# A change to a kernel

A Trainium2 kernel in Tile. Each change is traced through the code before it is run; then its result is given, and at the end why.

## The inputs

From the reference program:

~~~python
D_MODEL = 1024
BATCH = 1
SEQ = 256
DEPTH = 1
HEAD_DIM = 64
MOBA_HEADS = 8
DSA_HEADS = 8
N_HEADS = MOBA_HEADS + DSA_HEADS
MIX_WIDTH = N_HEADS * HEAD_DIM
MOBA_WIDTH = MOBA_HEADS * HEAD_DIM
DSA_WIDTH = DSA_HEADS * HEAD_DIM
MOBA_BLOCK = 256
MOBA_TOPK = 3
IDX_HEADS = 4
IDX_DIM = 64
DSA_TOPK_MAX = 256
N_BUCKETS = 32
MAX_DISTANCE = 4096
PEER_HEADS = 8
PEER_NKEYS = 128
PEER_EXPERTS = PEER_NKEYS * PEER_NKEYS
PEER_DKEY = 256
PEER_TOPK = 16
Q_CHUNK = 128
T_CHUNK = 128
EPS = 1e-6
PROJ_SIZES = (MOBA_WIDTH, MOBA_WIDTH, MOBA_WIDTH, DSA_WIDTH, DSA_WIDTH, DSA_WIDTH,
              IDX_HEADS * IDX_DIM, IDX_DIM, IDX_HEADS)
PROJ_WIDTH = 3 * MOBA_WIDTH + 3 * DSA_WIDTH + IDX_HEADS * IDX_DIM + IDX_DIM + IDX_HEADS
DEPTH_2 = 2
N_MIXERS = 2
ROPE_THETA = 10000.0
NORM_EPS = 1e-6
Q_BLOCK = 128
NSA_Q_HEADS = D_MODEL // HEAD_DIM
NSA_KV_HEADS = 4
NSA_GROUP = NSA_Q_HEADS // NSA_KV_HEADS
CMP_BLOCK = 32
CMP_STRIDE = 16
CMP_HIDDEN = 4 * HEAD_DIM
SEL_BLOCK = 64
def setup_inputs(seed=0):
    out = dict(first_inputs(seed))
    for name, value in second_inputs(seed + 1).items():
        if name != "x":
            out[name + "_2"] = value
    return out
def setup_inputs(seed=0):
    import zlib
    import numpy as np
    out = dict(_drawn_inputs(seed))
    spreads = {}
    factors = {'norm_attn': 7.068,
     'norm_ffn': 6.368,
     'norm_final': 7.559,
     'nsa_phi_b1_2': 44.17,
     'nsa_phi_b2_2': 41.144,
     'swa_sinks_2': 12.721,
     'ada_b_2': 3.611,
     'norm_g_2': 2.931,
     'nsa_cmp_pe_2': 4.271}
    for name, (base, spread) in spreads.items():
        noise = np.random.default_rng([zlib.crc32(name.encode()), seed]).standard_normal(out[name].shape)
        drawn = base * np.exp(spread * noise) if base else spread * noise
        out[name] = __import__('jax').numpy.asarray(drawn.astype(out[name].dtype))
    for name, factor in factors.items():
        out[name] = (out[name] * factor).astype(out[name].dtype)
    return out
~~~

## The kernel

This version passes the check below. Parts that the changes do not touch are left out, as marked.

~~~python
from collections import deque
import numpy as np
import concourse.bass as bass
from concourse import mybir
from concourse._compat import with_exitstack
F32 = mybir.dt.float32
F32R = mybir.dt.float32r
BF = mybir.dt.bfloat16
I32 = mybir.dt.int32
U32 = mybir.dt.uint32
AF = mybir.ActivationFunctionType
OP = mybir.AluOpType
AX = mybir.AxisListType.X
T, KC = 256, 8
BIG, HUGE, EPS = 1e30, 3e38, 1e-6
NE = 128
LN_EXP = "natural_log_exp_and_others"
RAW = 3
N1 = 48
# ... lines 20 to 24 left out
    at, n = {}, 0
    for name, w in spec:
        at[name] = (n, n + w)
# ... lines 28 to 34 left out
def two_blocks_kernel(ctx, tc, cst, prm, x_in, pos_in, ada1, ada2, win_f, win_v, wout1, wq, subk, pu, pv,
                      nin_f, nin_v, phi1, phi2, nout, sin_f, sout, mup, mdown, out, dump=None):
    nc = tc.nc
    PE, ACT, DVE, POOL, SP = nc.tensor, nc.scalar, nc.vector, nc.gpsimd, nc.sync
    perm = ctx.enter_context(tc.tile_pool(name="perm", bufs=1))
    ring = ctx.enter_context(tc.tile_pool(name="ring", bufs=1))
    psum = ctx.enter_context(tc.tile_pool(name="psum", bufs=1, space=bass.MemoryType.PSUM))
# ... lines 42 to 46 left out
    hhi = perm.tile([128, KC, T], F32R, name="hhi")
    hlo = perm.tile([128, KC, T], F32R, name="hlo")
# ... lines 49 to 54 left out
    mods = perm.tile([128, 3, 48], F32, name="mods")
    aux = perm.tile([128, 64], F32, name="aux")
    eps = perm.tile([128, 1], F32, name="eps")
    prmt = perm.tile([128, P_N], F32, name="prmt")
    pick4 = perm.tile([128, 4], F32, name="pick4")
    rows = perm.tile([128, 512], F32, name="rows")
    wraw = perm.tile([128, RAW, 1024], F32, name="wraw")
    ident, ones_m = cres[:, 0:128], cres[:, 128:256]
# ... lines 63 to 71 left out
    class Arena:
        def __init__(self, start=0, end=NE * T):
            self.at, self.end = start, end
        def __call__(self, *shape):
            n = int(np.prod(shape))
            n += n % 2
            v = big[:, self.at:self.at + n]
            self.at += n
            assert self.at <= self.end, self.at
            return view(v[:, :int(np.prod(shape))], *shape)
        def many(self, count, *shape):
            return [self(*shape) for _ in range(count)]
    def ff(v):
        return v.bitcast(F32)
    def flat(v):
        return v.rearrange("p a b -> p (a b)")
# ... lines 88 to 96 stand in the diff
        def __call__(self):
            self.i += 1
            return self.v[(self.i - 1) % len(self.v)]
    def bank(tag):
        return psum.tile([128, 512], F32, name=f"ps_{tag}", tag=tag, bufs=1 if tag in "yz" else 2)
    bg, credit = deque(), [0.0]
    def later(cost, fn):
        bg.append((cost, fn))
    def tick(us):
        credit[0] = min(credit[0] + us, us)
        while bg and credit[0] > 0:
            cost, fn = bg.popleft()
            credit[0] -= cost
            fn()
    def drain(left=0):
        while len(bg) > left:
            bg.popleft()[1]()
    fills = deque()
    def fill(n=1):
        for _ in range(n):
            if fills:
                fills.popleft()()
# ... lines 119 to 131 stand in the diff
    fw, vw = blocks(win_f), blocks(win_v)
    plan = fw[0:3] + vw[0:4] + fw[3:11] + vw[4:8] + fw[11:]
    plan += blocks(wout1) + blocks(wq)
    bu, bv = blocks(pu), blocks(pv)
    plan += bu[:N1]
# ... lines 137 to 145 stand in the diff
            self.loaded = self.done = self.used = 0
            self.parts = {}
        def load(self):
            while self.loaded < len(plan):
                i = self.loaded - RAW
                if i >= 0 and (self.used <= i if isinstance(plan[i], tuple) else self.done <= i):
                    return
                src = plan[self.loaded]
                SP.dma_start(wraw[:, self.loaded % RAW], src[1] if isinstance(src, tuple) else src)
                self.loaded += 1
        def split(self, upto):
            while self.done < min(upto, len(plan)):
# ... lines 158 to 163 left out
                else:
                    hi = ring.tile([128, 1024], F32R, name="whi", tag="whi", bufs=3)
                    lo = ring.tile([128, 1024], F32R, name="wlo", tag="wlo", bufs=3)
                    ACT.activation(hi, w, AF.Copy)
                    DVE.tensor_tensor(lo, w, ff(hi), op=OP.subtract)
# ... lines 169 to 177 stand in the diff
    def lin(ps):
        w = []
        def part(q):
            if q == 0:
                w.extend(ws.get())
            hi, lo = w
            for k in (2 * q, 2 * q + 1):
                c = slice(k * 128, (k + 1) * 128)
                PE.matmul(ps(), hi[:, c], hhi[:, k], start=(k == 0), stop=False)
                PE.matmul(ps(), hi[:, c], hlo[:, k], start=False, stop=False)
                PE.matmul(ps(), lo[:, c], hhi[:, k], start=False, stop=(k == KC - 1))
        return [lambda q=q: part(q) for q in range(4)]
    def lin_pair_q(done, n=2):
        b = []
        def ps(i):
            if not b:
                b.append(bank("mm"))
            return b[0][:, i * T:(i + 1) * T]
        for i in range(n):
# ... lines 197 to 216 stand in the diff
            tick(us)
        return b
    def lin_tok_q(dst):
        b = []
        def part(g):
            if g == 0:
                b.extend(bank("mm") for _ in range(2))
            hi, lo = ws.get()
# ... lines 225 to 234 left out
        fills.extend([lambda g=g: part(g) for g in range(4)])
# ... lines 236 to 240 left out
    class Acc:
        def __init__(self):
            self.b = [bank("a"), bank("a"), bank("y"), bank("z")]
        def out(self, d):
            return self.b[d // 2][:, (d % 2) * T:(d % 2 + 1) * T]
        def add(self, ah, al, first, last):
            hi, lo = ws.get()
            for d in range(8):
                c, o = slice(d * 128, (d + 1) * 128), self.out(d)
                PE.matmul(o, hi[:, c], ah, start=first and d % 2 == 0, stop=False, skip_group_check=True)
                PE.matmul(o, hi[:, c], al, start=False, stop=False, skip_group_check=True)
                PE.matmul(o, lo[:, c], ah, start=False, stop=last, skip_group_check=True)
    split_i = [0]
    def split_act(a):
        i = split_i[0] % 2
        split_i[0] += 1
        ACT.activation(ahi[:, i], a, AF.Copy)
        DVE.tensor_tensor(alo[:, i], a, ff(ahi[:, i]), op=OP.subtract)
        return ahi[:, i], alo[:, i]
    class Ada:
        def __init__(self, l, s, cnd, bias, src=None, slots=None, ahead=4, on=SP):
# ... lines 262 to 284 stand in the diff
            ACT.activation(rows, self.ps, AF.Copy)
        def turn(self):
            ps = bank("s")
            for a in range(4):
                PE.matmul(ps[:, 0:16].rearrange("p (c a) -> p a c", a=4)[:, a], rows[:, a * 128:(a + 1) * 128],
# ... lines 290 to 307 stand in the diff
            for c in range(4):
                PE.matmul(ps[32 * c:32 * c + 32], ones_m[:, 0:32], self.acc[:, c * 512:(c + 1) * 512],
                          start=True, stop=True, skip_group_check=True)
            ACT.activation(rows, ps, AF.Copy, scale=1024.0)
    class Norm:
        def __init__(self, ar):
            self.sq = Ring(ar.many(4, T))
# ... lines 315 to 328 stand in the diff
            DVE.scalar_tensor_tensor(dst, t, 1.5, dst, op0=OP.add, op1=OP.mult)
    def make_h(nrm, r, b):
        t = [nrm.sq(), None]
        DVE.tensor_tensor(t[0], y[:, 0], r, op=OP.mult)
        for k in range(KC):
            if k + 1 < KC:
                t[(k + 1) % 2] = nrm.sq()
                DVE.tensor_tensor(t[(k + 1) % 2], y[:, k + 1], r, op=OP.mult)
            u, c = t[k % 2], b[:, k:k + 1]
            ACT.activation(hhi[:, k], u, AF.Identity, bias=c)
            DVE.scalar_tensor_tensor(hlo[:, k], u, c, ff(hhi[:, k]), op0=OP.add, op1=OP.subtract)
    def scale1p(dst, m, g):
        DVE.scalar_tensor_tensor(dst, m, 1.0, g, op0=OP.add, op1=OP.mult)
    class Attn:
        def __init__(self, ar):
            self.p, self.pt, self.st = Ring(ar.many(3, 2, 384)), Ring(ar.many(2, 2, 384)), Ring(ar.many(4, 16))
            self.j1 = self.j2 = None
            self.direct, self.kept = False, 0
        def scores(self, j):
            a, b = j["s"] = bank("s"), bank("s")
            PE.matmul(a[:, 0:256], j["q"][:, 0:128], j["kz"][:, :, 0:128], start=True, stop=True)
            PE.matmul(b, j["q"][:, 128:256], flat(j["kz"]), start=True, stop=True)
# ... lines 351 to 357 stand in the diff
                for i in range(2):
                    DVE.tensor_tensor_reduce(p[:, e, QT[i]], nb[e][i], ps[e][i], 1.0, init, OP.add, OP.min,
# ... lines 360 to 387 left out
        def evac(self, j, e):
# ... lines 389 to 392 left out
        def pv(self, j):
# ... lines 394 to 402 left out
            if j["last"]:
                k = j["m"]
                if self.direct:
                    ACT.activation(hhi[:, k], yb[:, 0:T], AF.Copy)
                    DVE.tensor_tensor(hlo[:, k], yb[:, 0:T], ff(hhi[:, k]), op=OP.subtract)
                if dump or not self.direct:
                    ACT.activation(y[:, k], yb[:, 0:T], AF.Copy)
                    self.kept = k + 1
# ... lines 411 to 421 stand in the diff
                self.soft(j)
            elif self.j1:
# ... lines 424 to 433 stand in the diff
    def split_y(k):
        ACT.activation(hhi[:, k], y[:, k], AF.Copy)
        DVE.tensor_tensor(hlo[:, k], y[:, k], ff(hhi[:, k]), op=OP.subtract)
    QT = (slice(0, 128), slice(128, 384))
# ... lines 438 to 441 left out
    cond, mul, iwt, m8, mulp = (aux[:, a:b] for a, b in ((0, 16), (16, 24), (24, 32), (32, 40), (40, 48)))
    ACT.activation(cond, prmt[:, 0:16], AF.Silu)
    ACT.preload_act_table_set(LN_EXP)
    ar = Arena()
    nrm = Norm(ar)
# ... lines 447 to 460 stand in the diff
        POOL.memset(nbr[:, T:384], BIG)
        nbd = dram.tile([16, 384], F32, name="nbd")
        POOL.dma_start(nbd, nbr)
        da = nbd[:]
        return da
    def bias_skew(da):
        SP.dma_start(skew, bass.AP(tensor=da.tensor, offset=da.offset, ap=[[1, 128], [384, 16], [1, T]]))
    def bias_flip(h):
        b = bank("a")
        PE.matmul(b, flip, flat(skew[:, h:h + 2]), start=True, stop=True)
        ACT.activation(flat(nb[:, h:h + 2]), b, AF.Copy)
    nrm.start("mm")
    for k in range(KC):
        nrm.add(x[:, k], k)
# ... lines 475 to 488 stand in the diff
        ACT.activation(hhi[:, k], y[:, k], AF.Identity, bias=mods[:, 0, c], scale=mul[:, c])
        DVE.tensor_scalar(y[:, k], y[:, k], mul[:, c], mods[:, 0, c], op0=OP.mult, op1=OP.add)
        DVE.tensor_tensor(hlo[:, k], y[:, k], ff(hhi[:, k]), op=OP.subtract)
    iq, ik, ikz, rel = ar(2, T), ar(T), ar(2, T), ar(2, 2 * T)
    wk, selp = ar.many(2, 384), ar(384)
    POOL.memset(ikz, 0.0)
    ACT.activation(flat(iq), lin_pair(outer=True), AF.Copy)
# ... lines 496 to 498 left out
    sq = nrm.sq()
# ... lines 500 to 523 left out
    def idx_round(tt, i):
        o, src, dst = QT[tt], wk[i % 2], wk[(i + 1) % 2]
        DVE.max(m8, src[:, o])
        DVE.match_replace(dst[:, o], m8, src[:, o], -HUGE)
        if i == 7:
            DVE.tensor_scalar(selp[:, o], dst[:, o], -2e38, BIG, op0=OP.is_gt, op1=OP.mult)
    for tt in range(2):
        idx_scores(tt)
# ... lines 532 to 543 stand in the diff
        ACT.activation(q, b[:, T:2 * T], AF.Copy, scale=-0.125)
        for e in range(2):
# ... lines 546 to 613 stand in the diff
    make_h(nrm, rv, mods[:, 0, 24:32])
    ar = Arena(N1 * T)
    sk, io = ar(16, 128), ar(128)
# ... lines 617 to 623 stand in the diff
    c2_ring, eq, sel, den = Ring(ar.many(2, NCAND)), ar.many(2, 128, 16), ar(2, 2, 128), ar(2, 2, 8)
    def top16(src, tmp, val, ind):
        DVE.max(val[:, 0:8], src)
        DVE.max_index(ind[:, 0:8], val[:, 0:8], src)
# ... lines 628 to 630 left out
    def lists(h, s):
        def one(tt, p):
            top16(s[:, 2 * tt + p], s2_ring(), top[:, tt, h, p], idx[:, tt, h, p])
        for tt in range(2):
            for p in range(2):
                later(1.15, lambda tt=tt, p=p: one(tt, p))
    def scores_of(h, qt):
        b = view(bank("a"), 4, 128)
# ... lines 639 to 645 stand in the diff
    prev = None
    for h in range(8):
        b = lin_pair(outer=(h == 0))
        qt = qt_ring()
# ... lines 650 to 715 left out
        later(2.0, lambda tt=tt: candidates(tt))
        for h in range(8):
            later(0.85, lambda tt=tt, h=h: best(tt, h))
        later(0.3, lambda tt=tt: softmax_a(tt))
    for tt in range(2):
        later(0.5, lambda tt=tt: softmax_b(tt))
# ... lines 722 to 725 left out
        later(0.3, lambda tt=tt: turn(tt))
    def up_block(us=0):
        b = bank("mm")[:, 0:T]
        for i, f in enumerate(lin(lambda: b)):
            f()
            if us:
                tick(us / 4)
        return b
    for i in range(N1):
        ACT.activation(act[:, i], up_block(1.45), AF.Gelu)
    drain()
# ... lines 737 to 758 left out
    adas = deque(f for l in range(1) for s in range(3)
                 for f in Ada(1 + l, s, cond[:, 8:16], P("b_ada2", 48 * l + 16 * s, 16)).steps())
    prev = None
    for t0 in range(0, T, 4):
        cur = gate_group(t0)
# ... lines 764 to 770 stand in the diff
        adas.popleft()()
    if dump:
        dump("gact", act[:, 0:N1])
    tmp_ring = Ring([yf[:, 0:T], yf[:, T:2 * T]])
    ar = Arena(16 * T)
    nrm = Norm(ar)
    rv = ar(T)
    cos, sin, rot, ang, kk = ar(T), ar(T), ar(128), ar(T), ar(T)
    cm, invc, valid, ncmp = ar(T), ar(1), ar(1), ar(30)
    base = ar.at
    p1, p2, posi = [ar(16, 256), ar(16, 256)], [ar(2, 64), ar(2, 64)], ar(T).bitcast(I32)
    base_nsa = ar.at
    accs, slots = Arena(0, 16 * T).many(2, 2048), Ring(Arena(16 * T).many(4, 1024))
# ... lines 784 to 795 stand in the diff
        magic = 12582912.0
        DVE.tensor_scalar(kk, ang, 1 / two_pi, magic, op0=OP.mult, op1=OP.add)
        DVE.tensor_scalar(kk, kk, magic, None, op0=OP.subtract)
# ... lines 799 to 802 left out
            DVE.scalar_tensor_tensor(ang, kk, -c, ang, op0=OP.mult, op1=OP.add)
    def rope_tables_2():
# ... lines 805 to 831 stand in the diff
        if i in once:
# ... lines 833 to 849 stand in the diff
        dump("sin", sin)
    def scales(l, i):
        scale1p(mulp, mods[:, 1 + l, 16 + 24 * i:24 + 24 * i], ng(l, 2 * i + 1))
# ... lines 853 to 855 left out
    def post_norm(last=False):
# ... lines 857 to 861 left out
        for k in range(KC):
# ... lines 863 to 866 left out
            if last:
                if k % 2:
                    SP.dma_start(out[:, k - 1:k + 1], x[:, k - 1:k + 1])
# ... lines 870 to 915 stand in the diff
            DVE.tensor_tensor(v, b, sin, op=OP.mult)
            if isinstance(dst, tuple):
                for e in range(2):
                    r = slice(e * 64, e * 64 + 64)
                    DVE.tensor_tensor(dst[e][r], u[r], v[r], op=OP.add)
            else:
                DVE.tensor_tensor(dst, u, v, op=OP.add)
# ... lines 923 to 929 stand in the diff
        DVE.tensor_scalar(gf, gf, 1.0, None, op0=OP.add)
        b = bank("a")
        for tt in range(2):
            PE.transpose(b[:, tt * 48:tt * 48 + 48], gf[0:48, tt * 128:tt * 128 + 128], ident[0:48, 0:48])
        DVE.reciprocal(gt.rearrange("p t a b -> p (t a b)"), b[:, 0:96])
        DVE.tensor_scalar(gt[:, 0, 0], gt[:, 0, 0], valid, None, op0=OP.mult)
    raw, x2 = Ring(ar.many(3, 2, T)), [ar(5, T), ar(5, T)]
    ropd = ar(2, T)
    ksz, kwz, vt, qr = ar(2, 2, T), ar(2, 2, T), ar(2, 512), ar(8, T)
# ... lines 939 to 946 left out
    def to_blocks(i, r):
        for c in range(2):
            for e in range(2):
                src = r[e * 64:e * 64 + 64, c]
# ... lines 951 to 973 left out
    def token_v():
        b = view(bank("a"), 4, 128)
        for g in range(4):
            for s in range(2):
                o = 64 * s + 32 * (g % 2)
                for c in range(2):
                    PE.matmul(b[o:o + 15, g, 0:64], hid[:, 1, c, g * 15:g * 15 + 15], p2[1][:, c],
                              start=(c == 0), stop=(c == 1))
                DVE.tensor_tensor(vbd[o:o + 15, g // 2, s, (g % 2) * 64:(g % 2) * 64 + 64], b[o:o + 15, g, 0:64],
                                  P("b2v")[o:o + 15], op=OP.add)
    def evac_raw(b, scale=1.0):
# ... lines 985 to 990 stand in the diff
    r = evac_raw(lin_pair(us=2.2))
    drain()
    to_blocks(1, r)
    to_blocks(0, ropd)
    for dst in (ksz, kwz):
        r = evac_raw(lin_pair(us=2.2))
# ... lines 997 to 1017 stand in the diff
                          start=True, stop=True)
        for tt in range(2):
            DVE.tensor_tensor(dd[:, tt], b[:, tt], ncmp[:, tt * 15:tt * 15 + 15].unsqueeze(1).to_broadcast([128, 4, 15]),
# ... lines 1021 to 1025 left out
        DVE.tensor_reduce(nm, dd, axis=AX, op=OP.min)
        DVE.tensor_tensor(df, df, per_head(nm), op=OP.subtract)
        ACT.activation(dd, dd, AF.Exp, scale=-1.0)
        DVE.tensor_reduce(dn, dd, axis=AX, op=OP.add)
        DVE.reciprocal(sc, dn)
# ... lines 1031 to 1037 stand in the diff
    at = Attn(Arena(0, 16 * T))
    cm_nb = [(cm[:, 128:T], cm)] * 2
    def nsa_jobs(m):
        yb, c = [], m // 4
        def pre(b):
            PE.matmul(b[:, 0:T], vbd[:, c, m % 2], pct[:, m // 2], start=True, stop=False, skip_group_check=True)
        r = []
        for br, kz in ((1, ksz), (2, kwz)):
            o = (br - 1) * 256 + c * 128
            j = dict(q=qr[:, m], kz=kz[:, c], nb=cm_nb, m=m, y=yb, first=(br == 1), last=(br == 2),
                     v=[[vt[:, i, o + e * 64:o + e * 64 + 64] for i in range(2)] for e in range(2)],
                     gate=gt[:, :, br, 2 * m:2 * m + 2].rearrange("p t e -> p e t"))
            if br == 1:
# ... lines 1051 to 1084 stand in the diff
    if dump:
        dump("x3", x)
    ar = Arena(base)
    rope = make_rope(ar)
# ... lines 1089 to 1092 left out
    raw, kz, vt, qr = Ring(ar.many(3, 2, T)), ar(2, T), ar(2, 128), ar(8, T)
# ... lines 1094 to 1102 left out
    at = Attn(ar)
    sw_nb = [(sw[:, 128:T], sw)] * 2
    def swa_job(m):
        return dict(q=qr[:, m], kz=kz, nb=sw_nb, m=m, y=[], first=True, last=True,
                    v=[[vt[:, i, e * 64:e * 64 + 64] for i in range(2)] for e in range(2)],
                    neg_sink=[nsink[:, 2 * m + e:2 * m + e + 1] for e in range(2)],
                    sink=[P("sinks", 2 * m + e, 1) for e in range(2)])
    lin_pair_q(evac_q(0))
# ... lines 1111 to 1131 stand in the diff
def _constants():
    f = np.float32
# ... lines 1134 to 1163 left out
    oh = np.zeros((32, 256), f)
    oh[bucket, np.arange(256)] = -1
# ... lines 1166 to 1209 left out
    gate = nin[:, 2560:2608].reshape(1024, 16, 3)[:, nslot].transpose(0, 2, 1).reshape(1024, 48)
    gate = np.concatenate([gate, np.zeros((1024, 80), f)], 1)
    kd = lambda n: nin[:, 1024 + 256 * n:1280 + 256 * n]
    swi = i["swa_w_in_2"][0]
    phi1 = i["nsa_phi_w1_2"][0].reshape(2, 16, 128, 256).transpose(0, 2, 1, 3)
    phi2 = i["nsa_phi_w2_2"][0].reshape(2, 2, 128, 64).transpose(0, 2, 1, 3)
# ... lines 1216 to 1239 left out
def kernel(**inputs):
# ... lines 1241 to 1245 left out
    for name, a in _layout(inputs).items():
        arrays[f"{name}_dram"] = a = np.ascontiguousarray(a)
        args.append(nc.dram_tensor(f"{name}_dram", a.shape, mybir.dt.from_np(a.dtype), kind="ExternalInput").ap())
# ... lines 1249 to 1254 left out
~~~

## The check

Each version is built for the chip and then run in the instruction-level simulator with its race detector on. The run must end, and the outputs must be finite and agree with the reference within bounds. A version can fail by a data race, a semaphore race, a deadlock, NaN or inf, wrong values, a read of memory that it has not written, or a refusal by the build. The simulator fills memory that was never written with NaN and refuses most reads of bytes that still belong to an earlier tile. Tile gives a tile its slot at its first write; tiles of one tag take their slots in the order in which the code first writes them, while other ready work may be reordered; a deadlock over slots is found when the kernel is built.

## Change 1, to the kernel above

~~~diff
--- before.py
+++ after.py
@@ -88,9 +88,9 @@
     def P(name, lo=0, n=None):
         a, b = PC[name]
         return prmt[:, a + lo:b if n is None else a + lo + n]
-    def const(dst, name, rows=128):
+    def const(dst, name, rows=128, on=SP):
         a, b = CC[name]
-        SP.dma_start(dst, cst[0:rows, a:b])
+        on.dma_start(dst, cst[0:rows, a:b])
     class Ring:
         def __init__(self, views):
             self.v, self.i = list(views), 0
@@ -119,13 +119,17 @@
     def flush():
         while fills:
             fills.popleft()()
+    def warm(n):
+        b = bank("s")
+        for _ in range(n):
+            PE.matmul(b[:, 0:128], ident, ident, start=True, stop=True)
     def blocks(ap):
         return [ap[i] for i in range(ap.shape[0])]
     def mlp_plan(l):
         u, d = blocks(mup[l]), blocks(mdown[l])
-        r = [u[0]]
+        r = u[0:2]
         for i in range(32):
-            r += u[i + 1:i + 2] + [d[i]]
+            r += u[i + 2:i + 3] + [d[i]]
         return r
     def ada_plan(ap, s):
         return [("raw", ap[s, i]) for i in range(16)]
@@ -137,9 +141,9 @@
     for i in range(3):
         plan += ada_plan(ada2[0], i)
     for i in range(NE):
-        plan += [bv[i]] + bu[N1 + i:N1 + i + 1]
+        plan += bu[N1 + i:N1 + i + 1] + [bv[i]]
     fw, vw = blocks(nin_f), blocks(nin_v)
-    plan += fw[0:9] + vw + fw[9:17] + blocks(nout) + mlp_plan(0)
+    plan += fw[0:11] + vw + fw[11:17] + blocks(nout) + mlp_plan(0)
     plan += blocks(sin_f) + blocks(sout) + mlp_plan(1)
     class Stream:
         def __init__(self):
@@ -169,9 +173,9 @@
                     self.parts[self.done] = (hi, lo)
                 self.done += 1
             self.load()
-        def get(self, raw=False):
+        def get(self, raw=False, ahead=3):
             assert raw == isinstance(plan[self.used], tuple), self.used
-            self.split(self.used + 3)
+            self.split(self.used + ahead)
             self.used += 1
             return self.parts.pop(self.used - 1)
     ws = Stream()
@@ -197,20 +201,25 @@
             fills.extend(lin(lambda i=i: ps(i)))
         last = fills.pop()
         fills.append(lambda: (last(), done(b[0])))
+    def lin_outer(n=2):
+        b, w = bank("mm"), []
+        def part(k):
+            if k == 0:
+                w.extend(ws.get(ahead=3 - i) for i in range(n))
+            for i, (hi, lo) in enumerate(w):
+                o, c = b[:, i * T:(i + 1) * T], slice(k * 128, (k + 1) * 128)
+                PE.matmul(o, hi[:, c], hhi[:, k], start=(k == 0 and i == 0), stop=False, skip_group_check=True)
+                PE.matmul(o, hi[:, c], hlo[:, k], start=False, stop=False, skip_group_check=True)
+                PE.matmul(o, lo[:, c], hhi[:, k], start=False, stop=(k == KC - 1), skip_group_check=True)
+        return b, deque((lambda k=k: part(k)) for k in range(KC))
     def lin_pair(n=2, us=1.3, outer=False):
+        if outer:
+            b, parts = lin_outer(n)
+            for f in parts:
+                f()
+                tick(us * n / 8)
+            return b
         b = bank("mm")
-        if outer:
-            w = [ws.get() for _ in range(n)]
-            for k in range(KC):
-                for i, (hi, lo) in enumerate(w):
-                    o, c = b[:, i * T:(i + 1) * T], slice(k * 128, (k + 1) * 128)
-                    last = k == KC - 1
-                    PE.matmul(o, hi[:, c], hhi[:, k], start=(k == 0 and i == 0), stop=False, skip_group_check=True)
-                    PE.matmul(o, hi[:, c], hlo[:, k], start=False, stop=False, skip_group_check=True)
-                    PE.matmul(o, lo[:, c], hhi[:, k], start=False, stop=last, skip_group_check=True)
-                if k % 2:
-                    tick(us * n / 4)
-            return b
         for i in range(n):
             for f in lin(lambda: b[:, i * T:(i + 1) * T]):
                 f()
@@ -262,23 +271,24 @@
             self.m, self.cnd, self.b, self.i = mods[:, l, 16 * s:16 * s + 16], cnd, bias, 0
             self.src, self.slots, self.ahead, self.on, self.w = src, slots, ahead, on, deque()
         def load(self):
-            while len(self.w) < self.ahead and self.i + len(self.w) < 16:
+            n = 16 - 2 * self.i
+            while len(self.w) < min(self.ahead, n):
                 w = self.slots()
-                self.on.dma_start(w, self.src[self.i + len(self.w)])
+                self.on.dma_start(w, self.src[16 - n + len(self.w)])
                 self.w.append(w)
         def get(self):
             if self.slots is None:
-                return ws.get(raw=True)
+                return [ws.get(raw=True, ahead=2 - i) for i in range(2)]
             self.load()
-            return self.w.popleft()
+            return [self.w.popleft() for _ in range(2)]
         def step(self):
-            k, half = divmod(self.i, 2)
-            if self.i == 0:
+            k = self.i
+            if k == 0:
                 self.ps = bank("z")
             w = self.get()
-            for c in range(2):
-                r = (2 * half + c) * 32
-                PE.matmul(self.ps[r:r + 32], self.cnd[:, k:k + 1].to_broadcast([128, 32]), w[:, c * 512:(c + 1) * 512],
+            for c in range(4):
+                PE.matmul(self.ps[32 * c:32 * c + 32], self.cnd[:, k:k + 1].to_broadcast([128, 32]),
+                          w[c // 2][:, (c % 2) * 512:(c % 2 + 1) * 512],
                           start=(k == 0), stop=(k == KC - 1), skip_group_check=True)
             self.i += 1
         def evac(self):
@@ -290,18 +300,19 @@
                           pick4, start=True, stop=True)
             DVE.tensor_tensor(self.m, ps[:, 0:16], self.b, op=OP.add)
         def steps(self):
-            return [self.step] * 16 + [self.evac, self.turn]
+            return [self.step] * KC + [self.evac, self.turn]
     class AdaV(Ada):
         def __init__(self, *args, acc, **kw):
             super().__init__(*args, **kw)
             self.acc = acc
         def step(self):
-            k, half = divmod(self.i, 2)
-            w, a, c = self.get(), self.acc[:, half * 1024:(half + 1) * 1024], self.cnd[:, k:k + 1]
-            if k == 0:
-                DVE.tensor_scalar(a, w, c, None, op0=OP.mult)
-            else:
-                DVE.scalar_tensor_tensor(a, w, c, a, op0=OP.mult, op1=OP.add)
+            k, c = self.i, self.cnd[:, self.i:self.i + 1]
+            for half, w in enumerate(self.get()):
+                a = self.acc[:, half * 1024:(half + 1) * 1024]
+                if k == 0:
+                    DVE.tensor_scalar(a, w, c, None, op0=OP.mult)
+                else:
+                    DVE.scalar_tensor_tensor(a, w, c, a, op0=OP.mult, op1=OP.add)
             self.i += 1
         def evac(self):
             ps = bank("s")
@@ -315,14 +326,18 @@
             self.tmp, self.tmp2 = ar(T), ar(T)
         def start(self, tag="s"):
             self.ps = bank(tag)[:, 0:T]
-        def add(self, src, k, n=KC):
+        def square(self, src):
             s = self.sq()
             ACT.activation(s, src, AF.Square)
+            return s
+        def acc(self, s, k, n=KC):
             PE.matmul(self.ps, ones_m, s, start=(k == 0), stop=(k == n - 1))
-        def finish(self, dst, scale=1.0):
-            v, t = self.tmp, self.tmp2
-            ACT.activation(dst, self.ps, AF.Ln, bias=eps, scale=scale)
-            DVE.tensor_scalar(v, self.ps, scale, EPS, op0=OP.mult, op1=OP.add)
+        def add(self, src, k):
+            self.acc(self.square(src), k)
+        def finish(self, dst, scale=1.0, src=None):
+            v, t, src = self.tmp, self.tmp2, self.ps if src is None else src
+            ACT.activation(dst, src, AF.Ln, bias=eps, scale=scale)
+            DVE.tensor_scalar(v, src, scale, EPS, op0=OP.mult, op1=OP.add)
             ACT.activation(dst, dst, AF.Exp, scale=-0.5)
             DVE.tensor_tensor(t, dst, dst, op=OP.mult)
             DVE.scalar_tensor_tensor(t, t, -0.5, v, op0=OP.mult, op1=OP.mult)
@@ -351,7 +366,7 @@
         def soft(self, j):
             (a, b), p, st = j["s"], self.p(), self.st()
             j["p"], j["st"] = p, st
-            nb = j["nb"]() if callable(j["nb"]) else j["nb"]
+            nb = j["nb"]
             ps = [[a[:, e * 128:(e + 1) * 128], b[:, e * 256:(e + 1) * 256]] for e in range(2)]
             for e in range(2):
                 init = j["neg_sink"][e] if "sink" in j else HUGE
@@ -411,11 +426,17 @@
         def split(self):
             self.direct = True
             for k in range(self.kept):
-                later(0.35, lambda k=k: split_y(k))
-        def push(self, j=None, fills=(2, 2)):
+                split_y(k)
+            self.pre = lin_outer()
+            return self.pre
+        def project(self, n):
+            for _ in range(n):
+                self.pre[1].popleft()()
+        def push(self, j=None, fills=(2, 2), proj=(0, 0)):
             if j:
                 self.scores(j)
             fill(fills[0])
+            self.project(proj[0])
             if self.j1:
                 self.transp(self.j1)
             if j:
@@ -424,10 +445,11 @@
                 self.evac(self.j1, 1)
             if self.j1:
                 self.evac(self.j1, 0)
+            tick(1.2)
+            fill(fills[1])
+            self.project(proj[1])
             if j:
                 self.norm(j)
-            tick(1.0)
-            fill(fills[1])
             if self.j2:
                 self.pv(self.j2)
             self.j1, self.j2 = j, self.j1
@@ -447,14 +469,13 @@
     rv = ar(T)
     nb, cm = ar(16, T), ar(T)
     SP.dma_start(x, x_in)
-    ad = Arena(NE * T - 6144 - 8192)
-    slots = Ring(ad.many(8, 1024))
+    slots = Ring(Arena(NE * T - 6144 - 6144).many(6, 1024))
     tm = Arena(NE * T - 6144)
     oh, nbr, flip, skew = tm(T), tm(384)[0:16], tm(128), tm(16, T)
+    const(oh[0:32], "onehot", 32, ACT)
+    const(flip, "flip", 128, ACT)
+    const(cm, "causal", 128, ACT)
     def bias_rows():
-        const(oh[0:32], "onehot", 32)
-        const(flip, "flip")
-        const(cm, "causal")
         b = bank("s")
         PE.matmul(b[0:16, 0:T], P("relT")[0:32], oh[0:32], start=True, stop=True)
         ACT.activation(nbr[:, 0:T], b[0:16, 0:T], AF.Copy)
@@ -475,14 +496,20 @@
     nrm.finish(rv)
     for k in range(KC):
         DVE.tensor_tensor(y[:, k], x[:, k], rv, op=OP.mult)
-    adas = [Ada(0, s, cond[:, 0:8], P("b_ada", 16 * s, 16), ada1[s], slots, 7) for s in range(3)]
-    for i, f in enumerate(adas[0].steps()):
+    ada = Ada(0, 0, cond[:, 0:8], P("b_ada", 0, 16), ada1[0], slots, 6)
+    da = None
+    for i, f in enumerate(ada.steps()):
         f()
-        if i == 8:
+        if i == 2:
             da = bias_rows()
-        if i == 15:
+            ws.load()
+        if i == 6:
             ws.split(3)
-    adas[1].load()
+    adas, turns = deque(), deque()
+    for s in (1, 2):
+        a = Ada(0, s, cond[:, 0:8], P("b_ada", 16 * s, 16), ada1[s], slots, 4).steps()
+        adas += a[0:KC]
+        turns += a[KC:]
     scale1p(mul, mods[:, 0, 8:16], P("n_attn"))
     for k in range(KC):
         c = slice(k, k + 1)
@@ -532,12 +559,13 @@
         for i in range(8):
             later((0.45, 0.85)[tt], lambda tt=tt, i=i: idx_round(tt, i))
     flush()
-    at = Attn(ar)
+    tm2 = Arena(NE * T - 6144)
+    at = Attn(tm2)
     q_ring, k_ring = Ring(ar.many(2, T)), Ring(ar.many(2, 2, T))
     for v in k_ring.v:
         POOL.memset(v, 0.0)
-    assert ar.at <= NE * T - 6144 - 8192
-    nbs_ring = Ring(Arena(NE * T - 6144).many(2, 2, 384))
+    assert ar.at <= NE * T - 6144 - 6144, ar.at
+    nbs_ring = Ring(tm2.many(2, 2, 384))
     ready = deque()
     def evac_qk(b):
         q, kz = q_ring(), k_ring()
@@ -546,68 +574,86 @@
             r = slice(e * 64, e * 64 + 64)
             ACT.activation(kz[r, e], b[r, 0:T], AF.Copy)
         ready.append((q, kz))
+    nbs = {}
+    def add_selection(p):
+        t = nbs[p] = nbs_ring()
+        for e in range(2):
+            h = 2 * p + e
+            DVE.tensor_tensor(t[:, e, QT[0]], nb[:, h, 128:T], selp[:, QT[0]], op=OP.add)
+            DVE.tensor_tensor(t[:, e, QT[1]], nb[:, h], selp[:, QT[1]], op=OP.add)
     def t5_job(p):
         q, kz = ready.popleft()
         vt = vm if p < 4 else vd
         c = (p % 4) * 128
-        def nbs():
-            r = [(nb[:, 2 * p + e, 128:T], nb[:, 2 * p + e]) for e in range(2)]
-            if p < 4:
-                return r
-            t = nbs_ring()
-            for e in range(2):
-                for i in range(2):
-                    POOL.tensor_tensor(t[:, e, QT[i]], r[e][i], selp[:, QT[i]], op=OP.add)
-            return [(t[:, e, QT[0]], t[:, e, QT[1]]) for e in range(2)]
-        return dict(q=q, kz=kz, nb=nbs, m=p, y=[], first=True, last=True,
+        if p < 4:
+            bias = [(nb[:, 2 * p + e, 128:T], nb[:, 2 * p + e]) for e in range(2)]
+        else:
+            t = nbs[p]
+            bias = [(t[:, e, QT[0]], t[:, e, QT[1]]) for e in range(2)]
+        return dict(q=q, kz=kz, nb=bias, m=p, y=[], first=True, last=True,
                     v=[[vt[:, i, c + e * 64:c + e * 64 + 64] for i in range(2)] for e in range(2)])
+    lin_pair_q(evac_qk)
     lin_pair_q(evac_qk)
     for h in range(0, 16, 2):
         fill()
         bias_flip(h)
-    flush()
+    fill(4)
     for p in range(8):
-        if p == 3:
+        if p == 2:
             lin_tok_q(vd)
-        a = adas[1 + p // 4]
+        if p < 6:
+            lin_pair_q(evac_qk)
+        if p >= 4:
+            drain()
         if p < 7:
-            lin_pair_q(evac_qk)
-            rest = [fills.pop() for _ in range(4)][::-1]
-            fills.extend([a.step, a.step] + rest + [a.step, a.step])
+            rest = [fills.popleft() for _ in range(min(len(fills), 4))]
+            fills.extendleft(rest[::-1] + [adas.popleft() for _ in range(2)])
+            at.push(t5_job(p), (6, 8 if p == 2 else 4))
         else:
-            fills.extend([a.step] * 4)
-        if p % 4 == 3:
-            fills.extend([a.evac, a.turn])
+            at.split()
+            flush()
+            fills.extend(adas)
+            at.push(t5_job(p), (1, 1), proj=(2, 2))
+        if 3 <= p < 7:
+            later(1.1, lambda p=p: add_selection(p + 1))
         if p == 4:
-            drain()
-        n = len(fills)
-        if p == 7:
-            at.split()
-        at.push(t5_job(p), (n // 2, n - n // 2))
-        tick(1.2)
-        flush()
-        tick(1.2)
+            fills.append(turns.popleft())
+            fills.append(turns.popleft())
+        tick(2.4)
+    at.push(proj=(1, 1))
     at.push()
-    at.push()
+    pre = at.pre
     if dump:
         dump("selp", selp)
         dump("y1", y)
     drain()
-    def out_proj(nrm, gate, mul):
+    def proj(nrm, pre, take):
+        pend = []
         for m in range(4):
-            b = lin_pair(outer=(m == 0))
-            for i in range(2):
-                k = 2 * m + i
-                DVE.scalar_tensor_tensor(x[:, k], b[:, i * T:(i + 1) * T], gate[:, k:k + 1], x[:, k],
-                                         op0=OP.mult, op1=OP.add)
-            if m == 0:
+            if m == 0 and pre:
+                b, parts = pre
+                for f in parts:
+                    f()
+            else:
+                b = lin_pair()
+            if m == 1:
                 nrm.start()
-            for i in range(2):
-                k = 2 * m + i
-                nrm.add(x[:, k], k)
-                ACT.activation(y[:, k], x[:, k], AF.Copy, scale=mul[:, k:k + 1])
+            for v, k in pend:
+                nrm.acc(v, k)
+            src = [take(2 * m + i, b[:, i * T:(i + 1) * T]) for i in range(2)]
+            pend = [(nrm.square(src[i]), 2 * m + i) for i in range(2)]
+        warm(4)
+        for v, k in pend:
+            nrm.acc(v, k)
+    def out_1(k, b):
+        DVE.scalar_tensor_tensor(x[:, k], b, mods[:, 0, 16 + k:17 + k], x[:, k], op0=OP.mult, op1=OP.add)
+        ACT.activation(y[:, k], x[:, k], AF.Copy, scale=mul[:, k:k + 1])
+        return x[:, k]
+    while turns:
+        turns.popleft()()
     scale1p(mul, mods[:, 0, 32:40], P("n_ffn"))
-    out_proj(nrm, mods[:, 0, 16:24], mul)
+    proj(nrm, pre, out_1)
+    warm(12)
     nrm.finish(rv)
     if dump:
         dump("x1", x)
@@ -617,7 +663,7 @@
     POOL.dma_start(sk, subk)
     const(io, "iota")
     DVE.tensor_copy(iota, io)
-    qt_ring, s_ring, s2_ring = Ring(ar.many(2, 2, T)), Ring(ar.many(3, 4, 128)), Ring(ar.many(2, 128))
+    qt_ring, s_ring, s2_ring = Ring(ar.many(2, 2, T)), Ring(ar.many(8, 4, 128)), Ring(ar.many(2, 128))
     top, idx, idxf = ar(2, 8, 2, 16), ar(2, 8, 2, 16).bitcast(U32), ar(2, 8, 2, 16)
     cand, gs, pos = ar(2, 8, NCAND), ar(2, 8, 16), ar(2, 8, 16).bitcast(U32)
     pf, ra, rb, step = (ar(2, 8, 16) for _ in range(4))
@@ -639,7 +685,6 @@
         for tt in range(2):
             for p in range(2):
                 PE.matmul(b[:, 2 * tt + p], qt[:, p, tt * 128:tt * 128 + 128], sk[:, 2 * h + p], start=True, stop=True)
-        drain(4)
         s = s_ring()
         ACT.activation(s, b, AF.Copy)
         lists(h, s)
@@ -764,7 +809,7 @@
         if prev:
             gate_apply(*prev)
         prev = cur
-        if adas:
+        if adas and t0 % 8:
             adas.popleft()()
     gate_apply(*prev)
     while adas:
@@ -784,12 +829,13 @@
     assert ar.at < 110 * T
     adas = deque()
     for s in range(3):
-        adas += AdaV(2, s, cond[:, 8:16], P("b_ada2", 48 + 16 * s, 16), ada2[1, s], slots, 2, ACT,
+        adas += AdaV(2, s, cond[:, 8:16], P("b_ada2", 48 + 16 * s, 16), ada2[1, s], slots, 4, SP,
                      acc=accs[s % 2]).steps()
     def rope_tables():
         SP.dma_start(posi, pos_in[0].partition_broadcast(128))
         for dst, name in ((rot, "rot"), (cm, "causal"), (invc, "inv"), (valid, "valid"), (ncmp, "cmp")):
             const(dst, name)
+    def rope_tables_1():
         DVE.tensor_copy(ang, posi)
         DVE.tensor_scalar(ang, ang, invc, None, op0=OP.mult)
         two_pi = 2 * np.pi
@@ -805,27 +851,31 @@
         ACT.activation(sin, ang, AF.Sin, scale=0.5)
         ACT.activation(kk, ang, AF.Sin, scale=0.25)
         ACT.preload_act_table_set(LN_EXP)
+    def rope_tables_3():
         DVE.tensor_tensor(cos, sin, sin, op=OP.mult)
         DVE.tensor_scalar(cos, cos, -2.0, 1.0, op0=OP.mult, op1=OP.add)
         DVE.tensor_tensor(kk, kk, kk, op=OP.mult)
         DVE.tensor_scalar(kk, kk, -4.0, 2.0, op0=OP.mult, op1=OP.add)
         DVE.tensor_tensor(sin, sin, kk, op=OP.mult)
-    def load_phi():
-        for i in range(2):
-            POOL.dma_start(p1[i], phi1[i])
-            POOL.dma_start(p2[i], phi2[i])
+    def load_phi(j):
+        i, m = divmod(j, 4)
+        SP.dma_start(p1[i][:, 4 * m:4 * m + 4], phi1[i, :, 4 * m:4 * m + 4])
+        if m == 3:
+            SP.dma_start(p2[i], phi2[i])
     ng = lambda l, i: P("ng2", (l * 4 + i) * 8, 8)
-    once = {NE - 8: rope_tables, NE - 6: rope_tables_2, NE - 10: load_phi}
+    once = {NE - 13: rope_tables, NE - 10: rope_tables_1, NE - 7: rope_tables_2, NE - 4: rope_tables_3}
+    for j in range(8):
+        once[66 + 6 * j if j else 116] = lambda j=j: load_phi(j)
     acc = Acc()
     nxt = split_act(act[:, 0])
     for i in range(NE):
-        cur, nxt = nxt, (split_act(act[:, i + 1]) if i + 1 < NE else None)
-        acc.add(*cur, first=(i == 0), last=(i == NE - 1))
         if N1 + i < NE:
             t = tmp_ring()
             ACT.activation(t, up_block(), AF.Gelu)
             DVE.tensor_tensor(act[:, N1 + i], act[:, N1 + i], t, op=OP.mult)
-        if i >= 34 and adas and (i % 8 != 7 if i < NE - N1 else i % 3 == 0):
+        cur, nxt = nxt, (split_act(act[:, i + 1]) if i + 1 < NE else None)
+        acc.add(*cur, first=(i == 0), last=(i == NE - 1))
+        if i >= 34 and adas and (i % 2 == 0 if i < NE - N1 else i % 6 == 0):
             if adas[0].__name__ != "step":
                 adas.popleft()()
             adas.popleft()()
@@ -833,17 +883,29 @@
             once[i]()
     assert not adas
     scale1p(mul, mods[:, 1, 8:16], ng(0, 0))
+    DVE.tensor_tensor(mul, mul, P("n_fin"), op=OP.mult)
+    nrm2 = Norm(Arena(0, 16 * T))
+    rv2, vv = Arena(8 * T).many(2, T)
     nrm.start()
+    nrm2.start()
     for k in range(KC):
         DVE.scalar_tensor_tensor(x[:, k], acc.out(k), mods[:, 0, 40 + k:41 + k], x[:, k], op0=OP.mult, op1=OP.add)
         nrm.add(x[:, k], k)
+        t = nrm2.sq()
+        ACT.activation(t, x[:, k], AF.Square, scale=P("n_fin", k, 1))
+        nrm2.acc(t, k)
+        ACT.activation(y[:, k], x[:, k], AF.Copy, scale=mul[:, k:k + 1])
+    warm(16)
     nrm.finish(rv)
-    nrm.start()
+    DVE.tensor_tensor(vv, rv, rv, op=OP.mult)
+    DVE.tensor_tensor(vv, vv, nrm2.ps, op=OP.mult)
+    nrm2.finish(rv2, src=vv)
+    DVE.tensor_tensor(rv2, rv2, rv, op=OP.mult)
+    make_h(nrm, rv2, mods[:, 1, 0:8])
     for k in range(KC):
-        DVE.scalar_tensor_tensor(x[:, k], x[:, k], P("n_fin", k, 1), rv, op0=OP.mult, op1=OP.mult)
-        nrm.add(x[:, k], k)
-        ACT.activation(y[:, k], x[:, k], AF.Copy, scale=mul[:, k:k + 1])
+        later(0.4, lambda k=k: DVE.scalar_tensor_tensor(x[:, k], x[:, k], P("n_fin", k, 1), rv, op0=OP.mult, op1=OP.mult))
     if dump:
+        drain()
         dump("xa", x)
         dump("mods", mods)
         dump("cos", cos)
@@ -870,46 +932,49 @@
             else:
                 nrm.add(x[:, k], k)
                 ACT.activation(y[:, k], x[:, k], AF.Copy, scale=mul[:, k:k + 1])
+                warm(1)
     def pre_norm(l, i):
+        warm(12)
         nrm.finish(rv)
         make_h(nrm, rv, mods[:, 1 + l, 24 * i:8 + 24 * i])
-    def mixer_out(l):
+    def mixer_out(l, pre):
+        def take(k, b):
+            DVE.tensor_scalar(y[:, k], b, mulp[:, k:k + 1], None, op0=OP.mult)
+            return b
         scales(l, 0)
-        for m in range(4):
-            b = lin_pair(outer=(m == 0))
-            if m == 0:
-                nrm.start()
-            for i in range(2):
-                k = 2 * m + i
-                nrm.add(b[:, i * T:(i + 1) * T], k)
-                ACT.activation(y[:, k], b[:, i * T:(i + 1) * T], AF.Copy, scale=mulp[:, k:k + 1])
+        proj(nrm, pre, take)
+        warm(8)
         post_norm()
     def mlp(l):
         pre_norm(l, 1)
         ar = Arena(base)
-        rl, sq = Ring(ar.many(2, T)), Ring(ar.many(2, T))
+        rl, sq = Ring(ar.many(2, T)), Ring(ar.many(3, T))
         scales(l, 1)
         def up(b):
             t, s = rl(), sq()
             ACT.activation(t, b, AF.Relu)
             DVE.tensor_tensor(s, t, t, op=OP.mult)
-            return split_act(s)
+            return s
         b = lin_pair(outer=True)
         acc = Acc()
-        cur, nxt = up(b[:, 0:T]), up(b[:, T:2 * T])
-        acc.add(*cur, first=True, last=False)
-        for i in range(1, 32):
-            cur, nxt = nxt, (up(up_block()) if i < 31 else None)
-            acc.add(*cur, first=False, last=(i == 31))
+        s = deque(up(b[:, i * T:(i + 1) * T]) for i in range(2))
+        nxt = split_act(s.popleft())
+        for i in range(32):
+            if i < 30:
+                s.append(up(up_block()))
+            cur, nxt = nxt, (split_act(s.popleft()) if s else None)
+            acc.add(*cur, first=(i == 0), last=(i == 31))
         nrm.start()
         for k in range(KC):
             nrm.add(acc.out(k), k)
             DVE.tensor_scalar(y[:, k], acc.out(k), mulp[:, k:k + 1], None, op0=OP.mult)
+        if l == 0:
+            warm(8)
         post_norm(last=(l == 1))
     def make_rope(ar):
         tr, t1 = Ring(ar.many(2, T)), Ring(ar.many(2, T))
         def rope(src, dst):
-            b = bank("a")[:, 0:T]
+            b = bank("mm")[:, 0:T]
             PE.matmul(b, rot, src, start=True, stop=True)
             u, v = tr(), t1()
             DVE.tensor_tensor(u, src, cos, op=OP.mult)
@@ -923,7 +988,6 @@
         return rope
     ar = Arena(base_nsa)
     rope = make_rope(ar)
-    pre_norm(0, 0)
     gt, gf = ar(2, 3, 16), ar(T)
     def gates(b):
         ACT.activation(gf, b[:, 0:T], AF.Exp, scale=-1.0)
@@ -985,6 +1049,12 @@
         r = raw()
         ACT.activation(flat(r), b, AF.Copy, scale=scale)
         return r
+    def evac_q(m):
+        def done(b):
+            r = evac_raw(b, -0.125)
+            for i in range(2):
+                later(0.5, lambda i=i: rope(r[:, i], qr[:, 2 * m + i]))
+        return done
     r = evac_raw(lin_pair(outer=True))
     for c in range(2):
         later(1.1, lambda c=c, r=r: rope(r[:, c], ropd[:, c]))
@@ -997,21 +1067,22 @@
         for c in range(2):
             later(1.4, lambda c=c, r=r, dst=dst: rope(r[:, c], (dst[:, c, 0], dst[:, c, 1])))
     gates(lin_pair(1))
+    evac_q(0)(lin_pair(us=2.2))
     hidden(1)
     hidden(0)
     ACT.preload_act_table_set(LN_EXP)
+    drain()
     lin_tok_q(vt)
+    fill(2)
+    token_v()
     fill()
-    drain()
-    fill()
-    token_v()
     token_k()
     flush()
     if dump:
         dump("kccz", kccz)
         dump("vbd", vbd)
     def compressed(n):
-        b = bank("s")[:, 0:120].rearrange("p (t s n) -> p t s n", t=2, s=4)
+        b = bank("mm")[:, 0:120].rearrange("p (t s n) -> p t s n", t=2, s=4)
         for tt in range(2):
             for i in range(2):
                 PE.matmul(b[:, tt, 2 * i:2 * i + 2], qr[:, 2 * n + i, tt * 128:tt * 128 + 128], kccz[:, n // 2],
@@ -1031,7 +1102,7 @@
         DVE.tensor_tensor(sc, sc, gt[:, :, 0, 4 * n:4 * n + 4], op=OP.mult)
         DVE.tensor_tensor(pc.rearrange("p t s n -> p (t s) n")[:, :, 0:15], df, per_head(sc), op=OP.mult)
     def compressed_t(n):
-        b = bank("a")
+        b = bank("mm")
         for tt in range(2):
             PE.transpose(b[:, tt * 128:tt * 128 + 128], pc[:, tt].rearrange("p a b -> p (a b)"), ident)
         ACT.activation(pct[:, n], b[:, 0:T], AF.Copy)
@@ -1051,34 +1122,39 @@
                 j["pre"] = pre
             r.append(j)
         return r
-    def evac_q(m):
-        def done(b):
-            r = evac_raw(b, -0.125)
-            for i in range(2):
-                later(1.1, lambda i=i: rope(r[:, i], qr[:, 2 * m + i]))
-        return done
-    lin_pair_q(evac_q(0))
-    flush()
+    lin_pair_q(evac_q(1))
+    fill(4)
     for n in range(4):
-        drain()
-        if n < 3:
-            lin_pair_q(evac_q(n + 1))
-        else:
-            at.split()
+        if n < 2:
+            lin_pair_q(evac_q(n + 2))
         compressed(n)
         fill(1)
         jobs = nsa_jobs(2 * n) + nsa_jobs(2 * n + 1)
-        at.push(jobs[0], (1, 1))
-        compressed_t(n)
-        for j in jobs[1:]:
-            at.push(j, (1, 1))
-        flush()
+        if n < 2:
+            at.push(jobs[0], (3, 0))
+            compressed_t(n)
+            at.push(jobs[1], (1, 1))
+            at.push(jobs[2], (1, 0))
+            at.push(jobs[3], (1, 0))
+        elif n == 2:
+            at.push(jobs[0], (3, 0))
+            compressed_t(n)
+            at.split()
+            at.push(jobs[1], proj=(1, 0))
+            at.push(jobs[2], proj=(1, 0))
+            at.push(jobs[3], proj=(1, 1))
+        else:
+            at.push(jobs[0])
+            compressed_t(n)
+            at.push(jobs[1], proj=(1, 0))
+            at.push(jobs[2])
+            at.push(jobs[3], proj=(1, 0))
+        drain()
     at.push()
     at.push()
-    drain()
     if dump:
         dump("y2", y)
-    mixer_out(0)
+    mixer_out(0, at.pre)
     if dump:
         dump("x2", x)
     mlp(0)
@@ -1111,21 +1187,24 @@
     fill()
     drain()
     flush()
-    for n in range(4):
-        drain()
-        if n < 3:
-            lin_pair_q(evac_q(n + 1))
+    for n in range(1, 4):
+        lin_pair_q(evac_q(n))
+    fill(2)
+    drain()
+    fill(2)
+    steps = [(4, 2), (2, 2), (2, 2), (2, 2), (2, 0)]
+    for m in range(8):
+        if m < 5:
+            at.push(swa_job(m), steps[m])
         else:
-            at.split()
-        at.push(swa_job(2 * n), (2, 2))
-        at.push(swa_job(2 * n + 1), (2, 2))
-        flush()
+            if m == 5:
+                at.split()
+            at.push(swa_job(m), proj=((1, 2), (0, 1), (0, 1))[m - 5])
+    at.push(proj=(1, 0))
     at.push()
-    at.push()
-    drain()
     if dump:
         dump("y3", y)
-    mixer_out(1)
+    mixer_out(1, at.pre)
     if dump:
         dump("x4", x)
     mlp(1)
~~~

### Trace

1. Hunks in order.
- `const` takes `on`. `warm(n)` writes a tag "s" bank that nobody reads.
- `mlp_plan`, `plan` and `fw[0:11]` reorder the weight stream.
- `Stream.get` gains `ahead`. `lin_outer` holds an "mm" bank in parts.
- `Ada`/`AdaV` take two blocks per step, so 8 steps and not 16.
- `Norm` is split into `square` and `acc`, and `finish` takes `src`.
- `Attn.split`/`project`/`push` feed parts of the next projection.
- Block 1: six `slots`, constants on the ACT queue, `Attn` and `nbs_ring` in `tm2`, `add_selection` on DVE, `turns`, a new fill schedule, `proj`.
- PEER: `s_ring` 8 deep, `AdaV` slots on SP, `rope_tables` in pieces, up before down, `nrm2` merged with the final norm.
- Block 2: `mixer_out` through `proj`, `mlp` one block ahead, `rope`/`compressed` in "mm", new fills for NSA and SWA.

2. Stream order, mlp. `r = u[0:2]`, then for i=0 `u[2], d[0]`, for i=29 `u[31], d[29]`, for i=30 and 31 only `d`. The code uses `lin_pair(outer=True)` for u0 and u1, then `up_block()` while i<30, then `acc.add`. The orders are equal. PEER has `bu[N1+i]`, `bv[i]`, and the loop now calls `up_block` before `acc.add`. `act[:, i+1]` for the split is read after slot N1+i is updated, which is 47 ahead. These agree.

3. Arena sums. `slots` takes 6*1024 = 6144 elements and ends at NE*T-6144. `tm` takes 256+384+128+4096 = 4864. `tm2` takes 3*768+2*768+4*16 = 3904 for `Attn` and 1536 for `nbs_ring`, 5440 in all, under 6144. `tm2` lies over `skew` and `flip`, but `at.push` comes after all `bias_flip` calls, and all are views of `big`, so the accesses are ordered.

4. Block 1 fills. Two `lin_pair_q` give 16 parts; eight `fill()` and `fill(4)` leave 4, with pair 0 ready.
- p=0: 4+8+2 ada = 14, push uses 10, 4 remain and pair 1 is ready.
- p=2: 4+4 (vd)+8+2 = 18, push uses 14, 4 remain. The order pairs 0 to 3, vd, pair 4 matches `fw[3:11] + vw[4:8] + fw[11:]`.
- p=5: 4+2 turns+8+2 = 16, uses 10, 6 remain. p=6: 8, uses 8, none remain.

Does `at.split()` before `flush()` at p=7 overwrite `hhi` that a waiting part still reads? The fills are empty there, so nothing does.

5. `lin_outer` at p=7. After push 6, `pv(4)` is done, so `kept` is 5 and `hhi[0..4]` are split. `proj=(2,2)` reads parts 0 to 3, `pv(5)` then writes 5, the next push reads 4 and 5, `pv(6)` and `pv(7)` follow, and `proj` runs 6 and 7. Each part has its writer before it.

6. Bank "z" with one buffer. Steps 0 and 1 of s=2 run in push 4, while the `evac` of s=1 is appended after push 4. The second "z" tile must wait for that `evac`. For its data the `evac` needs only the s=1 matmuls and the old readers of `rows`, and no s=2 step. Other ready work may be reordered past the blocked write, so no cycle is shown. With strict order the ACT copy of push 4 would stand in front of it, so this is a place of some doubt.

7. Tag "s" after PEER: `nrm` and `nrm2` hold both buffers and `warm(16)` is a third. It waits for `nrm.finish`, which uses ACT and DVE only and needs no later matmul. That closes. The `warm` operand `ident` is a constant already used by `ones_m`'s tile.

8. Raw ada blocks. `Ada` with `slots` None calls `[ws.get(raw=True, ahead=2 - i) for i in range(2)]`, and only afterwards emits the matmuls that read both. Does a second `get` release the first block's slot too early? `load` stops when `self.used <= i` for `i = self.loaded - RAW`, RAW being 3. `split` ends with `self.load()` outside its `while`, so it runs at every `get`.

Take block u as the first of a pair in mid-run.
- The first `get` has used=u. `split(u+2)` runs, then `load` fills up to loaded=u+3, since i=u gives `used <= u` and returns. Then used becomes u+1.
- The second `get` calls `split(u+2)`, with nothing to split, then `load`. Now i=u and used=u+1, so the test passes, and `SP.dma_start(wraw[:, self.loaded % RAW], ...)` is issued for block u+3 into slot (u+3)%3 = u%3.

9. Who reads that slot? The raw branch lies in lines left out, but the rule `self.used <= i if isinstance(plan[i], tuple)` holds a raw slot until it is used, whereas a split block is free at `done`; and no raw copy tile is among the printed `ring` tiles. The printed text thus treats a raw part as the view of `wraw` itself. The matmuls on `w[0]` are traced after the DMA for u+3. Tile follows the written order, so they wait for that DMA and read block u+3. The old code did one `get` per step, and its matmuls were emitted before the next `load` could take the slot.

10. Extent. For k=0, u=0: `w[0]` should be row block 0, half 0, and holds block 3, which is k=1, half 1. For k=3, u=6, it holds block 9. For k=7, u=14, it holds block 17 of the plan's continuation. `w[1]` is block u+1, whose slot needs used > u+1 and stays intact. So the first 1024 columns of each `ada2[0]` modulation are summed from wrong weights, in all three s. `turn` puts them into `mods[:, 1]`, which `make_h`, `scale1p` and `scales` use in the second network's first layer. No access is unordered and all bytes are written, so the result is finite.

11. Remaining places. `lin_outer` also calls `get` twice, but its parts are `whi`/`wlo` tiles, three each, and `ahead=3-i` allocates no fourth before the reads. `AdaV` and `Ada(0, ...)` use their own rings: with six slots and `ahead` 6 the next loads come after the reads of the two popped, and with four slots and `ahead` 4 likewise. `add_selection` p+1 is drained before `t5_job(p+1)`, with two slots alternating. The NSA fills of 8 per pair are drawn before the job that needs their `qr`, with `drain()` at each trip.

12. Weighing. Step 6 is only a possible stall and step 8 is met on every schedule, since the order is that of the code. The build and the race detector have nothing to object to in step 8, because Tile orders the DMA and the matmul. The forecast is a run that ends with finite outputs, wrong through the modulations of the first layer of block 2. What remains open is the left-out raw branch and how large those weights are.

Verdict before the run: it gives wrong values (chance of passing: 10 in 100).

### Result

The version deadlocked.

~~~text
DeadlockException: Deadlock detected!
Tile ps_z_1066 (needed by I-1071, InstMatmult from kernel.py::290) is waiting for a slot of tag 'z' of pool 'psum' (bufs=1); all of that tag's slots are held by ps_z_549.
If the tiles on a line above must be live at the same time, raise bufs= for their tag or give some of them another tag.
  line 1329, in kernel: with _tile.TileContext(nc) as tc:
~~~

## Trying a fix

Tag "z" has one buffer. The message names line 290, the matmul of `Ada.step`. At p=0 to 3 two entries of `adas` run each time, so s=1's eight steps end in push 3. In push 4 step 0 of s=2 makes `ps_z_1066`; its four loads precede I-1071. `ps_z_549` is s=1's bank. Its `evac`, appended after push 4, is written only in push 5. Step 6 trusted reordering; the build did not find that way out. A repair must write `evac` before push 4, and `turn` outside `scores` to `soft`, which hold both "s" banks. Directly after push 3 does both. `warm(16)` too writes a third "s" tile before either reader. Step 8's early raw `get`, likely a `wraw` view, is mended too.

~~~diff
--- before.py
+++ after.py
@@ -279,5 +279,5 @@
         def get(self):
             if self.slots is None:
-                return [ws.get(raw=True, ahead=2 - i) for i in range(2)]
+                return (ws.get(raw=True, ahead=2 - i) for i in range(2))
             self.load()
             return [self.w.popleft() for _ in range(2)]
@@ -286,9 +286,10 @@
             if k == 0:
                 self.ps = bank("z")
-            w = self.get()
-            for c in range(4):
-                PE.matmul(self.ps[32 * c:32 * c + 32], self.cnd[:, k:k + 1].to_broadcast([128, 32]),
-                          w[c // 2][:, (c % 2) * 512:(c % 2 + 1) * 512],
-                          start=(k == 0), stop=(k == KC - 1), skip_group_check=True)
+            for half, w in enumerate(self.get()):
+                for c in range(2):
+                    r = (2 * half + c) * 32
+                    PE.matmul(self.ps[r:r + 32], self.cnd[:, k:k + 1].to_broadcast([128, 32]),
+                              w[:, c * 512:(c + 1) * 512],
+                              start=(k == 0), stop=(k == KC - 1), skip_group_check=True)
             self.i += 1
         def evac(self):
@@ -617,7 +618,7 @@
         if 3 <= p < 7:
             later(1.1, lambda p=p: add_selection(p + 1))
-        if p == 4:
-            fills.append(turns.popleft())
-            fills.append(turns.popleft())
+        if p == 3:
+            turns.popleft()()
+            turns.popleft()()
         tick(2.4)
     at.push(proj=(1, 1))
@@ -896,6 +897,6 @@
         nrm2.acc(t, k)
         ACT.activation(y[:, k], x[:, k], AF.Copy, scale=mul[:, k:k + 1])
+    nrm.finish(rv)
     warm(16)
-    nrm.finish(rv)
     DVE.tensor_tensor(vv, rv, rv, op=OP.mult)
     DVE.tensor_tensor(vv, vv, nrm2.ps, op=OP.mult)
~~~

Bank "z" is now read before its successor is written, and `warm(16)` can take the "s" slot that `nrm.finish` frees. The lazy `get` writes the first raw block's matmuls before the second `get` may reload its slot. Without the two turns, push 5 leaves four fills and push 6 still ends pair 7 before `at.split()`. No memory is added. The open risk is `rope` in "mm" near left-out lines, where `lin_tok_q` could hold both banks. Chance of passing: 68 in 100.

The patched version passed the check.

The run confirms that reading the "z" bank before s=2 starts ends the deadlock (not run on a chip), and the patch cures that fault. It gives up running `evac` and `turn` among push 5's fills. "must write `evac` before push 4" is too strong: by the order of the code, `evac` at the front of push 4's `fills` would also come ahead of the first s=2 step. The `warm(16)` move and the raw `get`, a guess at left-out lines, were not tested alone.

## Why change 1 failed

Tile frees a slot only after all accessors of its tile, so with `bufs=1` the last read has to be issued ahead of the next tile's first write. The starting kernel kept that order: it queued `a.evac, a.turn` at `p % 4 == 3`, before any step of s=2. Change 1 put them into `turns` and queued them under `if p == 4:`, after push 4 had already written the first two steps of s=2.

On a chip. The build stops while the instructions are being ordered, so no program exists and nothing reaches a chip.

The trace in hindsight. Step 6 reached the place and the order of events, then let it go: "Other ready work may be reordered past the blocked write, so no cycle is shown." The step even named the ACT copy of push 4 as something that could stand in front of `evac`. The build showed that reordering is not to be relied on here; the message does not say what held `evac` back. Step 12 then ranked the place below step 8, although a refusal while building precedes any value.

Step 7's "That closes" rests on `nrm.finish` using ACT and DVE only and needing no later matmul. The patched version moves `warm(16)` behind `nrm.finish(rv)`.

Steps 8 to 10 rest on the raw part being a view of `wraw`, which is likely but lies in lines left out. On that reading the arithmetic holds: the second `get` loads block u+3 into slot u%3 before the matmuls. The first build stopped before any value, and the patched version changes that order, so neither run tests it.

To carry over. When a change moves the reads or the first writes of a tag's tiles, lay out the order of the code and check that, with `bufs=n`, fewer than n earlier tiles still await their last access at each tile's first write. Where n of them do, and those accesses wait for work behind that first write, the build may end in a deadlock as here.
